# A change to a kernel

A Trainium2 kernel in Tile for eight cores. Each change is traced through the code before it is run; then its result is given, and at the end why.

## The inputs

From the reference program:

~~~python
D_MODEL = 1024
BATCH = 1
SEQ = 1024
DEPTH = 1
GMLP_WIDTH = D_MODEL
GMLP_GROUPS = 8
GMLP_GROUP_DIM = GMLP_WIDTH // GMLP_GROUPS
GMLP_CHUNK = 128
HGRN_HEADS = 8
HGRN_DK = 128
HGRN_DV = D_MODEL // HGRN_HEADS
HGRN_KEY_WIDTH = HGRN_HEADS * HGRN_DK
HGRN_VAL_WIDTH = HGRN_HEADS * HGRN_DV
HGRN_CHUNK = 64
HGRN_SCALE = HGRN_DK ** -0.5
N_BRANCHES = 2
D_FF = -(-(8 * D_MODEL) // (3 * 256)) * 256
IN_SIZES = (GMLP_WIDTH, GMLP_WIDTH, HGRN_KEY_WIDTH, HGRN_KEY_WIDTH,
            HGRN_VAL_WIDTH, HGRN_VAL_WIDTH, D_MODEL, D_MODEL)
IN_WIDTH = sum(IN_SIZES)
NORM_EPS = 1e-6
kernel_name = "gmlp_hgrn2_gated_hybrid_block"
_drawn_inputs = setup_float32
def setup_float32(seed: int = 0) -> dict:
    key = jax.random.key(0)
    ks = jax.random.split(key, 16)
    f32 = jnp.float32
    def normal(k, shape, scale):
        return jax.random.normal(k, shape, f32) * scale
    return {
        "x": normal(ks[0], (BATCH, SEQ, D_MODEL), 1.0),
        "norm_mix_g": 1.0 + normal(ks[1], (DEPTH, D_MODEL), 0.05),
        "w_in": normal(ks[2], (DEPTH, D_MODEL, IN_WIDTH), D_MODEL ** -0.5),
        "gmlp_ln_g": 1.0 + normal(ks[3], (DEPTH, GMLP_WIDTH), 0.05),
        "gmlp_ln_b": normal(ks[4], (DEPTH, GMLP_WIDTH), 0.02),
        "gmlp_w_s": normal(ks[5], (DEPTH, GMLP_GROUPS, GMLP_CHUNK, GMLP_CHUNK), GMLP_CHUNK ** -0.5),
        "gmlp_b_s": 1.0 + normal(ks[6], (DEPTH, GMLP_GROUPS, GMLP_CHUNK), 0.1),
        "hgrn_lb_table": normal(ks[7], (DEPTH + 1, HGRN_KEY_WIDTH), 0.5),
        "hgrn_norm_g": 1.0 + normal(ks[8], (DEPTH, HGRN_DV * HGRN_HEADS), 0.05),
        "w_branch_a": normal(ks[9], (DEPTH, GMLP_WIDTH, D_MODEL), GMLP_WIDTH ** -0.5),
        "w_branch_b": normal(ks[10], (DEPTH, HGRN_VAL_WIDTH, D_MODEL), HGRN_VAL_WIDTH ** -0.5),
        "w_out": normal(ks[11], (DEPTH, D_MODEL, D_MODEL), D_MODEL ** -0.5),
        "norm_ffn_g": 1.0 + normal(ks[12], (DEPTH, D_MODEL), 0.05),
        "w_gate_up": normal(ks[13], (DEPTH, D_MODEL, 2 * D_FF), D_MODEL ** -0.5),
        "w_down": normal(ks[14], (DEPTH, D_FF, D_MODEL), D_FF ** -0.5),
        "norm_final_g": 1.0 + normal(ks[15], (D_MODEL,), 0.05),
    }
def setup_float32(seed=0):
    import zlib
    import numpy as np
    out = dict(_drawn_inputs(seed))
    spreads = {}
    factors = {'gmlp_ln_g': 4.974,
     'gmlp_ln_b': 24.535,
     'hgrn_norm_g': 3.755,
     'gmlp_b_s': 2.959,
     'norm_ffn_g': 2.784}
    for name, (base, spread) in spreads.items():
        noise = np.random.default_rng([zlib.crc32(name.encode()), seed]).standard_normal(out[name].shape)
        drawn = base * np.exp(spread * noise) if base else spread * noise
        out[name] = __import__('jax').numpy.asarray(drawn.astype(out[name].dtype))
    for name, factor in factors.items():
        out[name] = (out[name] * factor).astype(out[name].dtype)
    return out
def setup_inputs():
    return {k: jnp.asarray(v).astype(jnp.bfloat16) for k, v in setup_float32(0).items()}
~~~

## The kernel

This version passes the check below. Parts that the changes do not touch are left out, as marked.

~~~python
import math
import concourse.bass as bass
import concourse.tile as tile
from concourse import mybir
from concourse.kernels.custom_comms.operand import get_peer_info
from concourse.libnrt import PhysicalAddress, logical_to_physical_core_id
F32 = mybir.dt.float32
BF16 = mybir.dt.bfloat16
ACTF = mybir.ActivationFunctionType
ALU = mybir.AluOpType
ALL = ("core_a", "core_b", "hbm")
EPS = 1e-6
S, D, P = 1024, 1024, 128
NT = S // P
KO = D // P
DFF = 2816
NB = 11
OWN_FIRST = 5
def rank_pa(arm, r):
    base = arm.logical - arm.logical % 8
    return PhysicalAddress.from_phys(logical_to_physical_core_id(base + r, arm.node_id_4), node_id=arm.node_id_4)
def input_shard_spec():
    return {
        "x": (None, ALL, None),
        "gmlp_ln_g": (None, ALL),
        "gmlp_ln_b": (None, ALL),
        "gmlp_w_s": (None, ALL, None, None),
# ... lines 28 to 35 stand in the diff
    out = outs[0]
    x = ins["x"][0]
    w_in = ins["w_in"][0].rearrange("(ko p) (j h c) -> p ko j h c", p=P, j=8, h=8)
    wa_d = ins["w_branch_a"][0].rearrange("(ko p) n -> p ko n", p=P)
    wb_d = ins["w_branch_b"][0].rearrange("(ko p) n -> p ko n", p=P)
    wo_d = ins["w_out"][0].rearrange("(ko p) n -> p ko n", p=P)
    gu_d = ins["w_gate_up"][0].rearrange("(ko p) (t m n) -> p ko t m n", p=P, t=2, m=2)
    dn_d = ins["w_down"][0].rearrange("(m j p) n -> p m j n", m=2, p=P)
    def after(inst, on):
        tc.add_manual_dep(inst.ins, on.ins.name,
                          mybir.DependencyInfo(mybir.DependencyClass.Sync, mybir.DependencyReason.DATA),
                          reason="keep the DMA queues short around exchanges")
    from contextlib import ExitStack
    with ExitStack() as es:
        cst = es.enter_context(tc.sbuf_pool(name="cst", bufs=1))
        wts = es.enter_context(tc.sbuf_pool(name="wts", bufs=1))
        big = es.enter_context(tc.sbuf_pool(name="big", bufs=1))
        pmm = es.enter_context(tc.psum_pool(name="pmm", bufs=1))
        def mm_ps(shape=(P, 512), dt=F32, name="mm"):
            return pmm.tile(list(shape), dt, name=name, tag="mm", bufs=4)
        def tp_ps(shape=(P, 1024), dt=BF16, name="tp"):
            return pmm.tile(list(shape), dt, name=name, tag="tp", bufs=2)
        def sm_ps(shape=(P, 512), dt=F32, name="sm"):
            return pmm.tile(list(shape), dt, name=name, tag="sm", bufs=2)
        def q8(shape, name):
            return big.tile(list(shape), BF16, name=name, tag="q8", bufs=6)
        wq = [q8((P, KO, 4, P), f"wq{h}") for h in range(2)]
        xTa = [q8((P, 4, 8 * P), f"xT{h}") for h in range(2)]
        XP = ((0, 1), (1, 1), (2, 1), (3, 1), (4, 2), (6, 2))
        xpc = [xTa[k0 // 4][:, k0 % 4 : k0 % 4 + n, :].rearrange("p a b -> p (a b)")
               .rearrange("p (r f) -> p r f", r=8) for k0, n in XP]
        xk = [pc.rearrange("p r (k c) -> p r k c", k=n)[:, :, e, :] for (k0, n), pc in zip(XP, xpc) for e in range(n)]
        xT_mine = cst.tile([P, KO, P], BF16, name="xTm")
# ... lines 69 to 80 left out
        cc = es1.enter_context(
            tc.collective(
                replica_groups=[list(range(8))],
                shared_outs=[xTa[0][:], xTa[1][:], st_all[:], gt_all[:], aT_all[:], oT_all[:]],
                sems=4 + len(XP),
            )
        )
        s_st, s_gt, s_a, s_o = cc.sems[0:4]
        s_x = cc.sems[4 : 4 + len(XP)]
        PARTS = [3, 2, 0, 5, 1, 4, 6, 7]
        def wslot(slot):
            return wq[slot // 4][:, :, slot % 4, :]
        def load_w(slot, pid):
            return nc.sync.dma_start(
                out=wslot(slot),
                in_=w_in[:, :, PARTS[slot], bass.ds(pid, 1), :].rearrange("p ko o c -> p ko (o c)"),
            )
        vec = cst.tile([32, P], BF16, name="vec")
        nc.vector.memset(vec[:], 0.0)
        warm = cst.tile([P, 512], BF16, name="warm")
        nc.vector.memset(warm[:], 0.0)
        vecg = cst.tile([8, P], BF16, name="vecg")
        xown = cst.tile([P, D], BF16, name="xown")
        XC = 640
        es0 = ExitStack()
        es0.enter_context(tc.manual_schedule(engines={ET.SP}))
        nc.sync.dma_start(out=xown[:, 0:XC], in_=x[:, 0:XC])
        nc.scalar.dma_start(out=xown[:, XC:D], in_=x[:, XC:D])
        dum = cst.tile([P, 1], F32, name="dum")
        nc.scalar.activation(dum[:], warm[:, 0:1], ACTF.Sqrt)
        nc.sync.dma_start(out=vecg[:], in_=ins["norm_mix_g"].rearrange("o (k c) -> (o k) c", c=P))
        for arm in tc.SwitchCoreId([ET.SP]):
            for slot in (0, 1):
# ... lines 114 to 119 stand in the diff
        nc.sync.dma_start(out=vec[16:17, :], in_=ins["gmlp_ln_g"][:, :])
        nc.sync.dma_start(out=vec[17:18, :], in_=ins["hgrn_norm_g"][:, :])
        ident = cst.tile([P, P], BF16, name="ident")
        nc.gpsimd.memset(ident[:], 0.0)
        nc.gpsimd.affine_select(out=ident[:], in_=ident[:], pattern=[[-1, P]], compare_op=ALU.not_equal,
                                fill=1.0, base=0, channel_multiplier=1)
        mhalf = cst.tile([P, NT], F32, name="mhalf")
        nc.gpsimd.memset(mhalf[:], -0.5)
        wps_ = mm_ps()
        def keep_warm(n, cols=512):
            for _ in range(n):
                nc.tensor.matmul(wps_[:, 0:cols], lhsT=warm[:, 0:P], rhs=warm[:, 0:cols], start=True, stop=True)
        def rsqrt(out_t, ms):
            n = out_t.shape[1]
            nc.gpsimd.tensor_tensor(out=out_t[:], in0=ms, in1=mhalf[:, 0:n], op=ALU.pow)
        keep_warm(5)
        gps = tp_ps((P, 8), BF16)
        nc.tensor.transpose(gps[:], vecg[:], ident[0:8, 0:8])
        g_mix = cst.tile([P, 8], F32, name="g_mix")
        ss = cst.tile([P, 2], F32, name="ss")
        sq = s1.tile([P, D], BF16, name="sq")
        nc.vector.tensor_tensor_reduce(out=sq[:, 0:XC], in0=xown[:, 0:XC], in1=xown[:, 0:XC],
                                       scale=1.0 / D, scalar=EPS, op0=ALU.mult, op1=ALU.add, accum_out=ss[:, 0:1])
        nc.scalar.activation(sq[:, XC:D], xown[:, XC:D], ACTF.Square, scale=1.0 / 32.0, accum_out=ss[:, 1:2])
        rx = cst.tile([P, 1], F32, name="rx")
        nc.scalar.activation(rx[:], ss[:, 0:1], ACTF.Sqrt, bias=ss[:, 1:2])
        nc.vector.tensor_copy(out=g_mix[:], in_=gps[:])
        nc.vector.reciprocal(out=rx[:], in_=rx[:])
        keep_warm(5, 256)
        xs = s1.tile([P, D], BF16, name="xs")
        for k0, n in ((0, 1), (1, 1), (2, 2)):
            sl = slice(k0 * P, (k0 + n) * P)
            nc.vector.tensor_scalar(out=xs[:, sl], in0=xown[:, sl], scalar1=rx[:], scalar2=None, op0=ALU.mult)
        for k0 in (4, 6):
            sl = slice(k0 * P, (k0 + 2) * P)
            nc.scalar.activation(xs[:, sl], xown[:, sl], ACTF.Copy, scale=rx[:])
        incs = []
        for i, (k0, n) in enumerate(XP):
            tp = tp_ps((P, 2, P))
            for k in range(n):
                nc.tensor.transpose(tp[:, k, :], xs[:, (k0 + k) * P : (k0 + k + 1) * P], ident[:])
            x_done = nc.vector.tensor_tensor(out=xT_mine[:, k0 : k0 + n, :], in0=tp[:, 0:n, :],
                                             in1=g_mix[:, k0 : k0 + n].unsqueeze(2).to_broadcast([P, n, P]),
                                             op=ALU.mult)
            incs.append(cc.remote_dma_broadcast_einops(
                xpc[i], xT_mine[:, k0 : k0 + n, :].rearrange("p k c -> p (k c)"),
                remote_sem=s_x[i], repeat="R p f -> S p R f"))
        ones = cst.tile([P, P], BF16, name="ones")
        x_sent = nc.gpsimd.memset(ones[:], 1.0)
        for i in range(len(XP)):
            cc.wait_inc(s_x[i], incs[i], acquire=[xpc[i]])
        vps = tp_ps((P, 32), BF16)
        nc.tensor.transpose(vps[:], vec[:], ident[0:32, 0:32])
        vt = cst.tile([P, 32], F32, name="vt")
        nc.vector.tensor_copy(out=vt[:], in_=vps[:])
        g_ffn = vt[:, 8:16]
        ln_g = vt[:, 16:17]
        loads = []
        for slot in (4, 5, 2, 3, 6, 7):
            loads.append(load_w(slot, pid))
            if len(loads) == 1:
                after(loads[0], x_sent)
        wsr = cst.tile([P, P], BF16, name="wsr")
        after(nc.sync.dma_start(out=wsr[:], in_=ins["gmlp_w_s"][0, 0]), x_sent)
        bsr = cst.tile([1, P], BF16, name="bsr")
        after(nc.sync.dma_start(out=bsr[:], in_=ins["gmlp_b_s"][0]), x_sent)
        lnb = cst.tile([P, P], BF16, name="lnb")
        after(nc.sync.dma_start(out=lnb[:], in_=ins["gmlp_ln_b"][0:1, :].to_broadcast([P, P])), x_sent)
        def load(out, in_, depth=3):
            d = nc.sync.dma_start(out=out, in_=in_)
            after(d, loads[-depth])
            loads.append(d)
            return d
        wa, wb, wo = [wts.tile([P, KO, D], BF16, name=nm) for nm in ("wa", "wb", "wo")]
# ... lines 194 to 201 stand in the diff
            t = q8((P, KO, 2, n), f"gu{j}")
            for kh in range(2):
                ks = slice(kh * 4, kh * 4 + 4)
                for tt in range(2):
                    d = load(t[:, ks, tt, :],
                             gu_d[:, ks, tt, bass.ds(par, 1), j * 256 : j * 256 + n].rearrange("p k m n -> p k (m n)"), 2 if j == 3 else 4 if j < 3 else 3)
                    if on is not None and kh == 0 and tt == 0:
                        after(d, on)
            gus.append(t)
        th = s1.tile([P, S], F32, name="th")
        uT = s1.tile([P, S], BF16, name="uT")
        gs = s1.tile([P, S], BF16, name="gs")
        vg = s1.tile([P, NT, P], BF16, name="vg")
        iv = s1.tile([P, NT, P], BF16, name="iv")
        bst = s1.tile([P, NT, 6], F32, name="bst")
        def proj_k(ps, slot, h, ks):
            for k in ks:
                nc.tensor.matmul(ps[:].rearrange("p (r c) -> p r c", r=4), lhsT=wslot(slot)[:, k, :],
                                 rhs=xk[k][:, 4 * h : 4 * h + 4, :],
                                 start=(k == 0), stop=(k == KO - 1))
        def projT(slot, h):
            ps = mm_ps()
            proj_k(ps, slot, h, range(KO))
            return ps
        def u_half(h):
            ps = projT(2, h)
            nc.scalar.activation(uT[:, h * 512 : h * 512 + 512], ps[:], ACTF.Gelu_apprx_tanh)
        def g_act(h):
            ps = projT(3, h)
            thg = s1.tile([P, 512], F32, name="thg", bufs=2)
            nc.scalar.activation(thg[:], ps[:], ACTF.Tanh, scale=0.5)
            return ps, thg
        def g_mul(h, ps, thg):
            nc.vector.scalar_tensor_tensor(out=gs[:, h * 512 : h * 512 + 512], in0=thg[:], scalar=1.0, in1=ps[:],
                                           op0=ALU.add, op1=ALU.mult)
        def rows(c2, s0):
            ps = mm_ps((P, 2, 256))
            for e in range(2):
                c = 2 * c2 + e
                for k in range(KO):
                    nc.tensor.matmul(ps[:, e, :], lhsT=xk[k][:, c, :],
                                     rhs=wq[1][:, k, s0 : s0 + 2, :],
                                     start=(k == 0), stop=(k == KO - 1))
            return ps
        def v_evac(c2, ps):
            nc.scalar.activation(vg[:, 2 * c2 : 2 * c2 + 2, :], ps[:, :, 0:128], ACTF.Gelu_apprx_tanh)
# ... lines 248 to 254 left out
        def hgrn_decay(h, lf):
            c8 = slice(h * 8, h * 8 + 8)
            nc.vector.tensor_tensor_scan(out=A[:, c8, :].rearrange("p a b -> p (a b)"),
                                         data0=rst[:].rearrange("p a b -> p (a b)"),
                                         data1=lf[:], initial=0.0, op0=ALU.mult, op1=ALU.add)
            nc.vector.tensor_tensor(out=Dm[:, c8, :], in0=A[:, c8, :],
                                    in1=A[:, c8, 31:32].to_broadcast([P, 8, 64]), op=ALU.subtract)
        def k_half(h):
            kk = s1.tile([P, 512], F32, name="kk", bufs=2)
            nc.gpsimd.tensor_scalar(out=kk[:], in0=th[:, h * 512 : h * 512 + 512], scalar1=nc1[:], scalar2=c1[:],
                                    op0=ALU.mult, op1=ALU.add)
            return kk
        def hgrn_exp(h):
            dmf = Dm[:, h * 8 : h * 8 + 8, :].rearrange("p a b -> p (a b)")
            E2 = s1.tile([P, 512], F32, name="E2", bufs=2)
            nc.scalar.activation(E2[:], dmf, ACTF.Exp, scale=-1.0)
            E1 = s1.tile([P, 512], F32, name="E1", bufs=2)
            nc.scalar.activation(E1[:], dmf, ACTF.Exp, bias=lnsc[:])
            return E1, E2
        def kq_in(h, gates, q):
            sl = slice(h * 512, (h + 1) * 512)
            kk, (E1, E2) = gates
            nc.vector.tensor_tensor(out=kin[:, sl], in0=kk[:], in1=E2[:], op=ALU.mult)
            nc.vector.tensor_tensor(out=qin[:, sl], in0=q[:], in1=E1[:], op=ALU.mult)
        def f_act(h, ps):
            nc.scalar.activation(th[:, h * 512 : h * 512 + 512], ps[:], ACTF.Tanh, scale=0.5)
        def lf_act(h):
            lf = s1.tile([P, 512], F32, name="lf", bufs=2)
            nc.scalar.activation(lf[:], th[:, h * 512 : h * 512 + 512], ACTF.Ln, scale=c1[:], bias=c0[:])
            return lf
        def k_tr(h):
            tp = tp_ps((P, 4, P))
# ... lines 287 to 290 left out
        def k_ev(h, tp):
            nc.scalar.copy(out=kT[:, h * 4 : h * 4 + 4, :], in_=tp[:])
# ... lines 293 to 295 left out
        nc.vector.tensor_scalar(out=hg05[:], in0=vt[:, 17:18], scalar1=0.5, scalar2=None, op0=ALU.mult)
# ... lines 297 to 299 left out
        nc.scalar.activation(thl[:], dl[:], ACTF.Tanh, scale=0.5)
        lb = cst.tile([P, 1], F32, name="lb")
        nc.vector.tensor_scalar(out=lb[:], in0=thl[:], scalar1=0.5, scalar2=0.5, op0=ALU.mult, op1=ALU.add)
        c1 = cst.tile([P, 1], F32, name="c1")
        nc.vector.tensor_scalar(out=c1[:], in0=lb[:], scalar1=-0.5, scalar2=0.5, op0=ALU.mult, op1=ALU.add)
        c0 = cst.tile([P, 1], F32, name="c0")
        nc.vector.tensor_add(out=c0[:], in0=lb[:], in1=c1[:])
        nc1 = cst.tile([P, 1], F32, name="nc1")
        nc.vector.tensor_scalar(out=nc1[:], in0=c1[:], scalar1=-1.0, scalar2=None, op0=ALU.mult)
        epst = cst.tile([P, 1], F32, name="epst")
        nc.vector.memset(epst[:], EPS)
# ... lines 311 to 327 left out
        f = [mm_ps() for _ in range(2)]
        q = [sm_ps() for _ in range(2)]
# ... lines 330 to 339 left out
        nc.scalar.activation(dum[:], epst[:], ACTF.Exp)
# ... lines 341 to 343 left out
        vi = [rows(0, 0)]
# ... lines 345 to 347 left out
        vi.append(rows(1, 0))
# ... lines 349 to 352 left out
        nc.scalar.activation(gl[:], gexp[:], ACTF.Exp)
        vi.append(rows(2, 0))
# ... lines 355 to 358 left out
        vi.append(rows(3, 0))
# ... lines 360 to 362 left out
        wps = tp_ps((P, P))
# ... lines 364 to 371 left out
        def p_mm(g):
            pp = [sm_ps((P, 4, P)) for _ in range(2)]
# ... lines 374 to 378 left out
        def chain(g, pp, between=()):
            between = list(between)
            for c in range(8 * g, min(8 * g + 8, 15)):
                pc = pp[c % 2][:, (c // 2) % 4, :]
                Vn = s1.tile([P, P], F32, name="V", bufs=4)
                if state[0] is None:
                    nc.vector.tensor_copy(out=Vn[:], in_=pc)
                else:
                    nc.vector.scalar_tensor_tensor(out=Vn[:], in0=state[0][:], scalar=gl[:, c - 1 : c],
                                                   in1=pc, op0=ALU.mult, op1=ALU.add)
                state[0] = Vn
                U = s1.tile([P, P], BF16, name="U", bufs=15)
                if c % 2 == 0 or c > 7:
                    nc.scalar.activation(U[:], Vn[:], ACTF.Copy, scale=gl[:, c : c + 1])
                else:
                    nc.gpsimd.tensor_scalar(out=U[:], in0=Vn[:], scalar1=gl[:, c : c + 1], scalar2=None, op0=ALU.mult)
                Us[c + 1] = U
                for _ in range(3 if c >= 12 else 0):
                    if between:
                        between.pop(0)()
        def scores(h):
            sc = mm_ps((P, 4, P))
# ... lines 401 to 405 left out
        def o_mm(h):
            ops = sm_ps((P, 4, P))
# ... lines 408 to 417 left out
            nc.scalar.activation(o2[:], ops[:].rearrange("p a b -> p (a b)"), ACTF.Square)
# ... lines 419 to 432 left out
        inc = cc.remote_dma_broadcast_einops(
            st_all[:].rearrange("p r c s -> p r (c s)"), st_mine[:].rearrange("p c s -> p (c s)"),
            remote_sem=s_st, repeat="R p c -> S p R c")
        p1 = p_mm(1)
        scores(1)
        cc.wait_inc(s_st, inc, acquire=[st_all[:]])
# ... lines 439 to 444 left out
        stv = [
            lambda: nc.vector.tensor_tensor(out=m2[:], in0=st_all[:, :, :, 0], in1=st_all[:, :, :, 0], op=ALU.mult),
            lambda: nc.vector.reduce_sum(out=mu[:], in_=st_all[:, :, :, 0].rearrange("p r c -> p c r"),
                                         axis=mybir.AxisListType.X),
            lambda: nc.vector.tensor_tensor(out=m2[:], in0=m2[:], in1=st_all[:, :, :, 1], op=ALU.add),
            lambda: nc.vector.tensor_scalar(out=mu[:], in0=mu[:], scalar1=0.125, scalar2=None, op0=ALU.mult),
            lambda: nc.vector.reduce_sum(out=ex[:], in_=m2[:].rearrange("p r c -> p c r"), axis=mybir.AxisListType.X),
            lambda: nc.vector.tensor_mul(out=mm_[:], in0=mu[:], in1=mu[:]),
            lambda: nc.vector.scalar_tensor_tensor(out=var[:], in0=ex[:], scalar=0.125, in1=mm_[:], op0=ALU.mult,
                                                   op1=ALU.subtract),
            lambda: nc.vector.tensor_scalar(out=var[:], in0=var[:], scalar1=0.0, scalar2=EPS, op0=ALU.max, op1=ALU.add),
# ... lines 456 to 458 left out
        cps = tp_ps((P, P), F32)
# ... lines 460 to 465 left out
        def gate_half(t, h, ps=None):
            ps = ps or projT(6 + t, h)
            thgt = s1.tile([P, 4, P], F32, name="thgt", bufs=2)
            nc.scalar.activation(thgt[:].rearrange("p a b -> p (a b)"), ps[:], ACTF.Tanh, scale=0.5)
            return thgt
        def gate_out(t, h, thgt):
            return nc.vector.tensor_scalar(out=gt_mine[:, 4 * h : 4 * h + 4, t * P : (t + 1) * P], in0=thgt[:],
                                           scalar1=0.5, scalar2=0.5, op0=ALU.mult, op1=ALU.add)
        gate0 = gate_half(0, 0)
        vls = []
        for b in range(NT):
            vl = s1.tile([P, P], BF16, name="vl", bufs=8)
            nc.vector.tensor_scalar(out=vl[:], in0=vg[:, b, :], scalar1=mu[:, b : b + 1], scalar2=rv[:, b : b + 1],
                                    op0=ALU.subtract, op1=ALU.mult)
# ... lines 480 to 482 left out
        nc.scalar.activation(dum[:], epst[:], ACTF.Ln)
        ps01 = mm_ps()
        for h in range(2):
            sl = slice(h * 512, (h + 1) * 512)
            mx = mm_ps((P, 4, P))
# ... lines 488 to 492 left out
            nc.vector.scalar_tensor_tensor(out=t1[:], in0=mx[:], scalar=ln_g, in1=Cc[:].to_broadcast([P, 4, P]),
                                           op0=ALU.mult, op1=ALU.add)
            a_done = nc.vector.tensor_tensor(out=aT_mine[:, h * 4 : h * 4 + 4, :],
                                             in0=t1[:], in1=uT[:, sl].rearrange("p (a b) -> p a b", a=4), op=ALU.mult)
        inc = cc.remote_dma_broadcast_einops(aT_all[:], aT_mine[:], remote_sem=s_a, rearrange="R p S c -> S p R c")
        cc.wait_inc(s_a, inc, acquire=[aT_all[:]])
        load_gu(0, a_done)
        g_mul(1, *g1)
        lts = []
        for h in range(2):
            ssb = tp_ps((P, 512), F32)
            nc.tensor.matmul(ssb[:], lhsT=ones[:], rhs=(o0, o1)[h][1][:], start=True, stop=True)
            lt = s1.tile([P, 512], F32, name="lt", tag="E1", bufs=2)
            nc.scalar.activation(lt[:], ssb[:], ACTF.Ln, scale=1.0 / P, bias=epst[:])
            lts.append(lt)
        for h in range(2):
            sl = slice(h * 512, (h + 1) * 512)
            rs = s1.tile([P, 512], F32, name="rs", tag="E2", bufs=2)
            nc.scalar.activation(rs[:], lts[h][:], ACTF.Exp, scale=-0.5)
            on = s1.tile([P, 512], F32, name="on", tag="lf", bufs=2)
            nc.vector.tensor_tensor(out=on[:], in0=(o0, o1)[h][0][:].rearrange("p a b -> p (a b)"), in1=rs[:], op=ALU.mult)
            nc.vector.scalar_tensor_tensor(out=oT_mine[:, h * 4 : h * 4 + 4, :].rearrange("p a b -> p (a b)"),
                                           in0=on[:], scalar=hg05[:], in1=gs[:, sl], op0=ALU.mult, op1=ALU.mult)
        inc = cc.remote_dma_broadcast_einops(oT_all[:], oT_mine[:], remote_sem=s_o, rearrange="R p S c -> S p R c")
        cc.wait_inc(s_o, inc, acquire=[oT_all[:]])
        gate_out(0, 0, gate0)
        for t, h in ((0, 1), (1, 0), (1, 1)):
            g_done = gate_out(t, h, gate_half(t, h, ps01 if (t, h) == (0, 1) else None))
        nc.scalar.activation(dum[:], epst[:], ACTF.Silu)
        inc = cc.remote_dma_broadcast_einops(gt_all[:], gt_mine[:], remote_sem=s_gt, rearrange="R p S c -> S p R c")
# ... lines 523 to 529 stand in the diff
        load_gu(4)
# ... lines 531 to 551 stand in the diff
                o = (4 * h + c) * P
                for r in range(8):
                    nc.tensor.matmul(ps[:, c, :], lhsT=w[:, r, o : o + P], rhs=src[:, r, :],
                                     start=(r == 0), stop=(r == 7))
# ... lines 556 to 570 stand in the diff
            nc.vector.tensor_tensor(out=ma[:], in0=pas[h][:], in1=gt_all[:, h * 4 : h * 4 + 4, 0:128], op=ALU.mult)
            mas.append(ma)
        pos = [sm_ps((P, 4, P)) for _ in range(2)]
        for h in range(2):
            mb = fp.tile([P, 4, P], F32, name="mb", bufs=2)
            nc.vector.tensor_tensor(out=mb[:], in0=pbs[h][:], in1=gt_all[:, h * 4 : h * 4 + 4, 128:256], op=ALU.mult)
            nc.vector.tensor_tensor(out=mT[:, h * 4 : h * 4 + 4, :], in0=mas[h][:], in1=mb[:], op=ALU.add)
        for kh in range(2):
            for c in range(8):
                o = pos[c // 4][:, c % 4, :]
                if kh == 0:
                    nc.tensor.matmul(o, lhsT=xown[:, c * P : (c + 1) * P], rhs=ident[:], start=(c % 4 == 0), stop=False)
                for k in range(kh * 4, kh * 4 + 4):
                    nc.tensor.matmul(o, lhsT=wo[:, k, c * P : (c + 1) * P], rhs=mT[:, k, :],
                                     start=False, stop=(k == 7 and c % 4 == 3))
        sqT = fp.tile([P, KO, P], BF16, name="sqT")
        for h in range(2):
            hs = slice(h * 4, h * 4 + 4)
# ... lines 589 to 596 stand in the diff
            for tt in range(2):
                for k in range(KO):
                    nc.tensor.matmul(ps[:, tt, sides, :], lhsT=w[:, k, tt, o : o + P], rhs=hT2[:, sides, k, :],
                                     start=(k == 0), stop=(k == KO - 1))
        def gu_evac(ps, j, sides):
            n = sides.stop - sides.start
            tg = fp.tile([P, 2, P], F32, name="tg", bufs=2)
            nc.vector.tensor_tensor(out=tg[:, 0:n], in0=ps[:, 0, sides, :], in1=r2bc[:, sides, :], op=ALU.mult)
# ... lines 605 to 614 stand in the diff
        def own_k(ks, js):
            for j in js:
                o = (j % 2) * P
                for tt in range(2):
                    for k in ks:
                        nc.tensor.matmul(early[j][:, tt, 0, :], lhsT=gus[j // 2][:, k, tt, o : o + P],
                                         rhs=hT2[:, 0, k, :], start=(k == 0 and tt == 0),
                                         stop=(k == KO - 1 and tt == 1))
        own_k(range(0, 4), range(OWN_FIRST))
        rs_ps = tp_ps((P, 1), F32)
        for k in range(KO):
            nc.tensor.matmul(rs_ps[:], lhsT=sqT[:, k, :], rhs=ones[:, 0:1], start=(k == 0), stop=(k == KO - 1))
        r2 = fp.tile([P, 1], F32, name="r2")
        nc.vector.tensor_scalar(out=r2[:], in0=rs_ps[:], scalar1=EPS, scalar2=None, op0=ALU.add)
        nc.gpsimd.tensor_tensor(out=r2[:], in0=r2[:], in1=mhalf[:, 0:1], op=ALU.pow)
        r2h = fp.tile([P, 1], BF16, name="r2h")
        nc.vector.tensor_copy(out=r2h[:], in_=r2[:])
        r2l = fp.tile([P, 1], F32, name="r2l")
        nc.vector.tensor_tensor(out=r2l[:], in0=r2[:], in1=r2h[:], op=ALU.subtract)
        diag = fp.tile([P, 2, P], BF16, name="diag")
        nc.vector.tensor_scalar(out=diag[:, 0, :], in0=ident[:], scalar1=r2[:], scalar2=None, op0=ALU.mult)
        nc.vector.tensor_scalar(out=diag[:, 1, :], in0=ident[:], scalar1=r2l[:], scalar2=None, op0=ALU.mult)
        own_k(range(4, 8), range(0, 3))
        rps = tp_ps((P, P), F32)
# ... lines 639 to 646 stand in the diff
        gu_evac(early[2], 2, own)
# ... lines 648 to 663 stand in the diff
        for j in range(OWN_FIRST, NB):
            ps = mm_ps((P, 2, 2, P))
            gu_mm(ps, j, both)
            gu_evac(ps, j, both)
            if j == OWN_FIRST:
# ... lines 669 to 784 stand in the diff
~~~

## The check

Each version is built for the chip and then run in the instruction-level simulator with its race detector on. The run must end, and the outputs must be finite and agree with the reference within bounds. A version can fail by a data race, a semaphore race, a deadlock, NaN or inf, wrong values, a read of memory that it has not written, or a refusal by the build. The simulator fills memory that was never written with NaN and refuses most reads of bytes that still belong to an earlier tile. Tile gives a tile its slot at its first write; tiles of one tag take their slots in the order in which the code first writes them, while other ready work may be reordered; a deadlock over slots is found when the kernel is built. The race detector takes semaphore waits and drains, with what follows from them, as order. Queue order serves between TensorE's matmuls and transposes, except in the row-tile case below; on another engine it does not order a compute instruction's write after an earlier compute instruction's read, whatever the distance. It also counts as data races, when nothing orders them, two engines on one PSUM bank and 32-partition quadrant, reads included; two matmuls from different row tiles of one tiling mode into one bank and quadrant; and two Pool instructions in which different Q7 cores both read or both write the same 16 partitions, the cores being counted from each operand's start partition. A wait on an engine's compute instruction covers its earlier compute instructions. Most reads of SBUF or PSUM bytes last written under another tensor's name are refused, padding included.

## Change 1, to the kernel above

~~~diff
--- before.py
+++ after.py
@@ -28,8 +28,8 @@
         "gmlp_b_s": (None, ALL, None),
         "hgrn_lb_table": (None, ALL),
         "hgrn_norm_g": (None, ALL),
-        "w_down": (None, None, "hbm"),
-        "norm_final_g": ("hbm",),
+        "w_down": (None, None, ("core_b", "hbm")),
+        "norm_final_g": (("core_b", "hbm"),),
     }
 def kernel(tc, ins, outs):
     nc = tc.nc
@@ -114,6 +114,7 @@
                 load_w(slot, arm.logical % 8)
         pid = nc.sync.partition_id()
         par = pid & 1
+        quarter = pid & 3
         es0.close()
         nc.sync.dma_start(out=vec[18:20, :], in_=ins["hgrn_lb_table"][:, :])
         nc.sync.dma_start(out=vec[8:16, :], in_=ins["norm_ffn_g"].rearrange("o (k c) -> (o k) c", c=P))
@@ -194,8 +195,8 @@
         for t, src in ((wa, wa_d), (wb, wb_d), (wo, wo_d)):
             for h in range(8):
                 load(t[:, h : h + 1, :], src[:, h : h + 1, :])
-        fing = cst.tile([P, 512], BF16, name="fing")
-        load(fing[:], ins["norm_final_g"].rearrange("(o d) -> o d", o=1).to_broadcast([P, 512]))
+        fing = cst.tile([P, 256], BF16, name="fing")
+        load(fing[:], ins["norm_final_g"].rearrange("(o d) -> o d", o=1).to_broadcast([P, 256]))
         gus = []
         def load_gu(j, on=None):
             n = 256 if j < 5 else 128
@@ -523,7 +524,7 @@
         cc.wait_inc(s_gt, inc, acquire=[gt_all[:]])
         es1.close()
         fp = es.enter_context(tc.sbuf_pool(name="fp", bufs=1, reuse_waits="tile"))
-        dn = fp.tile([P, 2 * NB, 512], BF16, name="dn")
+        dn = fp.tile([P, 2 * NB, 256], BF16, name="dn")
         load_gu(1, g_done)
         load_gu(2)
         load_gu(3)
@@ -531,21 +532,25 @@
         load_gu(5)
         hT2 = fp.tile([P, 2, KO, P], BF16, name="hT2")
         r2bc = fp.tile([P, 2, P], F32, name="r2bc")
-        ffT = fp.tile([P, 2 * NB, 2, 2, 64], BF16, name="ffT")
-        ffS = fp.tile([P, NB, 2, 2, 64], BF16, name="ffS")
-        xh = fp.tile([P, 4, 2, 2, 64], BF16, name="xh")
-        xr = fp.tile([P, 4, P], BF16, name="xr")
-        def peer_send(pairs, sem):
+        ffT = fp.tile([P, 2, 2 * NB, 4, 2, 32], BF16, name="ffT")
+        ffS = fp.tile([P, NB, 4, 2, 32], BF16, name="ffS")
+        xr = fp.tile([P, 4, 2, 4, 32], BF16, name="xr")
+        def mask_n(arm, rank):
+            return bin(get_peer_info(rank_pa(arm, rank), arm.pa).peer_dma_mask).count("1")
+        def peer_send(moves, sem):
+            due = None
             for arm in tc.SwitchCoreId([mybir.EngineType.Pool]):
                 me = arm.logical % 8
-                inf = get_peer_info(arm.pa, rank_pa(arm, me ^ 1))
-                for o, i in pairs(me):
+                for x, o, i in moves(me):
+                    inf = get_peer_info(arm.pa, rank_pa(arm, me ^ x))
                     cc.remote_dma(o, i, remote_sem=sem, pid=inf.peer_pid, routing_id=inf.peer_routing_id,
                                   dma_engine_mask=inf.peer_dma_mask)
-            got = [o for o, _ in pairs(0)]
-            cc.wait_inc(sem, 16 * len(got), acquire=got)
+                n = sum(mask_n(arm, me ^ x) for x, _, _ in moves(me))
+                assert due in (None, n)
+                due = n
+            cc.wait_inc(sem, due, acquire=[o for _, o, _ in moves(0)])
         mT = fp.tile([P, KO, P], BF16, name="mT")
-        x2b = fp.tile([P, KO, 2, 64], BF16, name="x2b")
+        x2b = fp.tile([P, KO, 4, 32], BF16, name="x2b")
         def branch(w, src, h):
             ps = mm_ps((P, 4, P))
             for c in range(4):
@@ -556,15 +561,15 @@
             return ps
         pas = [branch(wa, aT_all, h) for h in range(2)]
         pbs = [branch(wb, oT_all, h) for h in range(2)]
-        y_all = wa[:].rearrange("p (f q) d -> p f q d", f=2)
-        ss_all = fp.tile([P, 2, 4, 2, 2], F32, name="ss_all")
-        nc.gpsimd.memset(ss_all[:], 1.0)
+        y_all = wa[:].rearrange("p (f q) d -> p f q d", f=4)
+        ss_all = fp.tile([P, 4, 2, 4, 2], F32, name="ss_all")
+        nc.gpsimd.memset(ss_all[:], 0.0)
         cc = es.enter_context(tc.collective(
             replica_groups=[list(range(8))],
-            shared_outs=[hT2[:], r2bc[:], ffT[:], xr[:], wa[:], ss_all[:]], sems=9))
+            shared_outs=[hT2[:], r2bc[:], ffT[:], xr[:], wa[:], ss_all[:]], sems=11))
         s_h, s_r = cc.sems[0:2]
         s_ff = cc.sems[2:4]
-        s_y = cc.sems[4:9]
+        s_y = cc.sems[4:11]
         mas = []
         for h in range(2):
             ma = fp.tile([P, 4, P], F32, name="ma", bufs=2)
@@ -589,8 +594,8 @@
             nc.vector.tensor_tensor(out=hT2[:, 0, hs, :], in0=pos[h][:],
                                     in1=g_ffn[:, hs].unsqueeze(2).to_broadcast([P, 4, P]), op=ALU.mult)
             nc.scalar.activation(sqT[:, hs, :], pos[h][:], ACTF.Square, scale=1.0 / 32.0)
-            nc.scalar.copy(out=x2b[:, hs], in_=pos[h][:].rearrange("p c (t f) -> p c f t", f=2))
-        peer_send(lambda me: [(hT2[:, 1], hT2[:, 0])], s_h)
+            nc.scalar.copy(out=x2b[:, hs], in_=pos[h][:].rearrange("p c (t f) -> p c f t", f=4))
+        peer_send(lambda me: [(1, hT2[:, 1], hT2[:, 0])], s_h)
         def gu_mm(ps, j, sides):
             w = gus[j // 2]
             o = (j % 2) * P
@@ -605,10 +610,10 @@
             nc.scalar.activation(tg[:, 0:n], tg[:, 0:n], ACTF.Silu)
             tu = fp.tile([P, 2, P], F32, name="tu", bufs=2)
             nc.vector.tensor_tensor(out=tu[:, 0:n], in0=ps[:, 1, sides, :], in1=r2bc[:, sides, :], op=ALU.mult)
-            done = nc.vector.tensor_tensor(out=ffT[:, j, :, sides, :], in0=tu[:, 0:n].rearrange("p s (t f) -> p f s t", f=2),
-                                           in1=tg[:, 0:n].rearrange("p s (t f) -> p f s t", f=2), op=ALU.mult)
+            done = nc.vector.tensor_tensor(out=ffT[:, 0, j, :, sides, :], in0=tu[:, 0:n].rearrange("p s (t f) -> p f s t", f=4),
+                                           in1=tg[:, 0:n].rearrange("p s (t f) -> p f s t", f=4), op=ALU.mult)
             for t in range(sides.start, sides.stop):
-                nc.scalar.copy(out=ffS[:, j, :, 1 - t, :], in_=ffT[:, j, :, t, :])
+                nc.scalar.copy(out=ffS[:, j, :, 1 - t, :], in_=ffT[:, 0, j, :, t, :])
             return done
         own, peer, both = slice(0, 1), slice(1, 2), slice(0, 2)
         early = [mm_ps((P, 2, 2, P)) for _ in range(4)] + [sm_ps((P, 2, 2, P))]
@@ -639,8 +644,8 @@
         for i in range(2):
             nc.tensor.matmul(rps[:], lhsT=ones[:], rhs=diag[:, i, :], start=(i == 0), stop=(i == 1))
         nc.scalar.copy(out=r2bc[:, 0, :], in_=rps[:])
-        peer_send(lambda me: [(r2bc[:, 1], r2bc[:, 0])], s_r)
-        nc.sync.dma_start(out=xh[:, :, :, 0, :], in_=x2b[:, bass.ds(par * 4, 4)])
+        peer_send(lambda me: [(1, r2bc[:, 1], r2bc[:, 0])], s_r)
+        nc.sync.dma_start(out=xr[:, 0], in_=x2b[:, bass.ds(quarter * 2, 2)])
         own_k(range(4, 8), range(3, OWN_FIRST))
         gu_evac(early[0], 0, own)
         own_done = gu_evac(early[1], 1, own)
@@ -648,16 +653,19 @@
         gu_evac(early[3], 3, own)
         gu_evac(early[4], 4, own)
         for m in range(2):
-            for j, n in ((0, 2), (2, 2), (4, 2), (6, 2), (8, 3)):
+            for j, n in ((0, 4), (4, 4), (8, 3)):
                 d = load(dn[:, m * NB + j : m * NB + j + n, :],
                          dn_d[:, bass.ds(1 - par if m else par, 1), j : j + n, :].rearrange("p m j n -> p (m j) n"), 3)
                 if m + j == 0:
                     after(d, own_done)
         def ff_send(i, a, b):
-            rows = (lambda me: [(xr[:], x2b[:, 4 - 4 * (me & 1) : 8 - 4 * (me & 1)].rearrange("p c f t -> p c (f t)"))]) if i == 0 else (lambda me: [])
-            peer_send(lambda me: [(ffT[:, NB + a : NB + b], ffS[:, a:b])] + rows(me), s_ff[i])
-            if i == 0:
-                nc.gpsimd.tensor_copy(out=xh[:, :, :, 1, :], in_=xr[:].rearrange("p c (f t) -> p c f t", f=2))
+            def moves(me):
+                out_ = [(1, ffT[:, 0, NB + a : NB + b], ffS[:, a:b]), (2, ffT[:, 1, a:b], ffT[:, 0, a:b]),
+                        (3, ffT[:, 1, NB + a : NB + b], ffS[:, a:b])]
+                if i == 0:
+                    out_ += [(x, xr[:, x], x2b[:, 2 * ((me ^ x) & 3) : 2 * ((me ^ x) & 3) + 2]) for x in (1, 2, 3)]
+                return out_
+            peer_send(moves, s_ff[i])
         for j in range(OWN_FIRST):
             gu_mm(early[j], j, peer)
             gu_evac(early[j], j, peer)
@@ -669,116 +677,106 @@
                 ff_send(0, 0, j + 1)
         ff_send(1, OWN_FIRST + 1, NB)
         nc.scalar.activation(dum[:], epst[:], ACTF.Sqrt)
-        ym = fp.tile([P, 2, 512], BF16, name="ym")
-        ssp = fp.tile([P, 4], F32, name="ssp")
-        def down(f, acc, c, n, js=range(2 * NB)):
+        ym = fp.tile([P, 4, 256], BF16, name="ym")
+        def down(f, acc, c, n, js):
             for i in range(n // P if js[0] == 0 else 0):
-                nc.tensor.matmul(acc[:, i * P : i * P + P], lhsT=xh[:, c // P + i, f].rearrange("p s t -> p (s t)"),
+                nc.tensor.matmul(acc[:, i * P : i * P + P], lhsT=xr[:, :, c // P + i, f, :],
                                  rhs=ident[:], start=(i == 0), stop=False)
             for j in js:
-                nc.tensor.matmul(acc[:, 0:n], lhsT=ffT[:, j, f].rearrange("p s t -> p (s t)"), rhs=dn[:, j, c : c + n],
-                                 start=False, stop=(j == js[-1] == 2 * NB - 1))
+                nc.tensor.matmul(acc[:, 0:n], lhsT=ffT[:, :, j, f].rearrange("p q s t -> p q (s t)"),
+                                 rhs=dn[:, j, c : c + n], start=False, stop=(js[0] != 0 and j == js[-1]))
             return acc
         def gain(f, acc, c, n):
             nc.vector.tensor_tensor(out=ym[:, f, c : c + n], in0=acc[:, 0:n], in1=fing[:, c : c + n], op=ALU.mult)
         def sum_sq(acc, n, out_):
             sq = fp.tile([P, 256], BF16, name="sq2", bufs=2)
             nc.scalar.activation(sq[:, 0:n], acc[:, 0:n], ACTF.Square, scale=1.0 / 32.0, accum_out=out_)
-        DIES = ((0, 2), (2, 4))
-        def mask_n(arm, rank):
-            return bin(get_peer_info(rank_pa(arm, rank), arm.pa).peer_dma_mask).count("1")
+        def parts(p):
+            if p == 0:
+                return [(slice(0, 128), slice(0, 128))]
+            w = 64 if p == 2 else 32
+            return [(slice((o ^ (32 * p)), (o ^ (32 * p)) + w), slice(o, o + w)) for o in range(0, 128, w)]
+        LAST = 3
+        def sem_y(f, q, sums):
+            return s_y[f if f < LAST else (LAST + q if sums else LAST + 2 + q)]
         def to_rank0(f, order):
             for arm in tc.SwitchCoreId([mybir.EngineType.Pool]):
                 me = arm.logical % 8
-                q, p = me // 2, me % 2
+                q, p = me // 4, me % 4
                 if me != 0:
                     inf = get_peer_info(arm.pa, rank_pa(arm, 0))
-                    parts = [(slice(0, 128), slice(0, 128))] if p == 0 else [(slice(64, 128), slice(0, 64)),
-                                                                             (slice(0, 64), slice(64, 128))]
                     for piece in order:
-                        for d, o in parts:
+                        for d, o in parts(p):
                             if piece is None:
                                 mv = ss_all[d, f, q, p], ss_all[o, f, 0, 0]
                             else:
                                 c0, c1 = piece
-                                mv = y_all[d, f, q, 512 * p + c0 : 512 * p + c1], ym[o, f, c0:c1]
-                            cc.remote_dma(mv[0], mv[1], remote_sem=sem_y(f, q // 2, piece is None), pid=inf.peer_pid,
+                                mv = y_all[d, f, q, 256 * p + c0 : 256 * p + c1], ym[o, f, c0:c1]
+                            cc.remote_dma(mv[0], mv[1], remote_sem=sem_y(f, q, piece is None), pid=inf.peer_pid,
                                           routing_id=inf.peer_routing_id, dma_engine_mask=inf.peer_dma_mask)
-        def sem_y(f, die, sums):
-            return s_y[0 if f == 0 else (1 if sums else 3) + die]
         def at_rank0(f):
             for arm in tc.SwitchCoreId([mybir.EngineType.Pool]):
                 if arm.logical % 8 == 0:
                     def count(lo, hi, n):
-                        return n * sum((1 + r % 2) * mask_n(arm, r) for r in range(max(1, 2 * lo), 2 * hi))
-                    if f == 0:
-                        cc.wait_inc(s_y[0], count(0, 4, 3), acquire=[y_all[:, f], ss_all[:, f]])
+                        return n * sum(len(parts(r % 4)) * mask_n(arm, r) for r in range(lo, hi))
+                    if f < LAST:
+                        cc.wait_inc(s_y[f], count(1, 8, 2), acquire=[y_all[:, f], ss_all[:, f]])
                     else:
-                        for die, (lo, hi) in enumerate(DIES):
-                            cc.wait_inc(sem_y(f, die, True), count(lo, hi, 1), acquire=[ss_all[:, f, lo:hi]])
-                        for die, (lo, hi) in enumerate(DIES):
-                            cc.wait_inc(sem_y(f, die, False), count(lo, hi, 3), acquire=[y_all[:, f, lo:hi]])
+                        for q, (lo, hi) in enumerate(((1, 4), (4, 8))):
+                            cc.wait_inc(sem_y(f, q, True), count(lo, hi, 1), acquire=[ss_all[:, f, q]])
+                        for q, (lo, hi) in enumerate(((1, 4), (4, 8))):
+                            cc.wait_inc(sem_y(f, q, False), count(lo, hi, 2), acquire=[y_all[:, f, q]])
         def rms(f, lo, hi):
             t = fp.tile([P, 2], F32, name="rms", bufs=4)
-            nc.vector.tensor_reduce(out=t[:], in_=ss_all[:, f, lo:hi].rearrange("p q c i -> p q (c i)"), op=ALU.add,
-                                    axis=mybir.AxisListType.X)
-            nc.scalar.activation(t[:], t[:], ACTF.Sqrt, bias=epst[:])
-            return t
+            nc.vector.tensor_reduce(out=t[:, 0 : hi - lo], in_=ss_all[:, f, lo:hi].rearrange("p q c i -> p q (c i)"),
+                                    op=ALU.add, axis=mybir.AxisListType.X)
+            nc.scalar.activation(t[:, 0 : hi - lo], t[:, 0 : hi - lo], ACTF.Sqrt, bias=epst[:])
+            return t[:, 0 : hi - lo]
         def inv(t):
-            nc.vector.reciprocal(out=t[:], in_=t[:])
-        def scale(f, q, t):
-            halves = [slice(0, 512), slice(512, 1024)]
-            for c in (halves if q < 2 else [slice(0, 1024)]):
-                src = ym[:, f, c] if q == 0 and c.start == 0 else y_all[:, f, q, c]
-                by = t[:, q % 2 : q % 2 + 1]
-                if (f, q, c.start) == (1, 0, 0):
-                    nc.scalar.activation(y_all[:, f, q, c], src, ACTF.Copy, scale=by)
+            nc.vector.reciprocal(out=t, in_=t)
+        def scale(f, q, by):
+            cuts = [(0, 256), (256, 512), (512, 1024)] if q == 0 else [(0, 512), (512, 1024)]
+            for c0, c1 in cuts:
+                src = ym[:, f, c0:c1] if q == 0 and c0 == 0 else y_all[:, f, q, c0:c1]
+                if (f, q, c0) == (LAST, 0, 0):
+                    nc.scalar.activation(y_all[:, f, q, c0:c1], src, ACTF.Copy, scale=by)
                 else:
-                    nc.vector.tensor_scalar(out=y_all[:, f, q, c], in0=src, scalar1=by, scalar2=None, op0=ALU.mult)
-        FIRST, SECOND = (0, 256), (256, 512)
+                    nc.vector.tensor_scalar(out=y_all[:, f, q, c0:c1], in0=src, scalar1=by, scalar2=None, op0=ALU.mult)
         def own_ss(f, i):
             return ss_all[:, f, 0, 0, i : i + 1]
-        LATE = [NB - 1] + [NB + j for j in range(OWN_FIRST + 1, NB)]
+        LATE = [h * NB + j for h in range(2) for j in range(OWN_FIRST + 1, NB)]
         SOON = [j for j in range(2 * NB) if j not in LATE]
-        accs = [down(0, tp_ps((P, 512), F32), c, 256, SOON) for c in (0, 256)]
-        acc = down(0, accs[0], 0, 256, LATE)
-        gain(0, acc, 0, 256)
-        sum_sq(acc, 256, own_ss(0, 0))
-        acc = down(0, accs[1], 256, 256, LATE)
-        sum_sq(acc, 256, own_ss(0, 1))
-        gain(0, acc, 256, 256)
-        to_rank0(0, (FIRST, SECOND, None))
-        at_rank0(0)
-        acc = down(1, sm_ps(), 0, 256)
-        gain(1, acc, 0, 256)
-        sum_sq(acc, 256, ssp[:, 0:1])
-        rs = [rms(0, lo, hi) for lo, hi in DIES]
-        inv(rs[0])
-        scale(0, 1, rs[0])
-        acc = down(1, sm_ps(), 256, 128)
-        sum_sq(acc, 128, ssp[:, 1:2])
-        gain(1, acc, 256, 128)
-        nc.vector.tensor_tensor(out=own_ss(1, 0), in0=ssp[:, 0:1], in1=ssp[:, 1:2], op=ALU.add)
-        scale(0, 0, rs[0])
-        acc = down(1, mm_ps(), 384, 128)
-        inv(rs[1])
-        scale(0, 2, rs[1])
-        sum_sq(acc, 128, own_ss(1, 1))
-        gain(1, acc, 384, 128)
-        scale(0, 3, rs[1])
-        to_rank0(1, (FIRST, (256, 384), None, (384, 512)))
-        at_rank0(1)
-        rs = [rms(1, lo, hi) for lo, hi in DIES]
-        inv(rs[0])
-        scale(1, 1, rs[0])
-        scale(1, 0, rs[0])
-        inv(rs[1])
-        scale(1, 2, rs[1])
-        scale(1, 3, rs[1])
-        ov = out[0].rearrange("(q p f) d -> q f p d", q=4, f=2)
+        jobs = [(0, tp_ps((P, 512), F32), 0, 256), (1, tp_ps((P, 512), F32), 0, 256), (2, sm_ps(), 0, 256),
+                (3, sm_ps(), 0, 128), (3, mm_ps(), 128, 128)]
+        for f, acc, c, n in jobs:
+            down(f, acc, c, n, SOON)
+        def finish(f):
+            t = rms(f, 0, 2)
+            inv(t)
+            scale(f, 0, t[:, 0:1])
+            scale(f, 1, t[:, 1:2])
+        for f, acc, c, n in jobs:
+            down(f, acc, c, n, LATE)
+            sum_sq(acc, n, own_ss(f, 0 if c == 0 else 1))
+            gain(f, acc, c, n)
+            if f < LAST:
+                to_rank0(f, ((0, 256), None))
+                at_rank0(f)
+                if f > 0:
+                    finish(f - 1)
+            elif c == 0:
+                finish(LAST - 1)
+        to_rank0(LAST, ((0, 128), None, (128, 256)))
+        at_rank0(LAST)
+        rs = [rms(LAST, q, q + 1) for q in range(2)]
+        for q in range(2):
+            inv(rs[q])
+            scale(LAST, q, rs[q])
+        ov = out[0].rearrange("(q p f) d -> q f p d", q=2, f=4)
         with tc.manual_schedule(engines={ET.SP}):
             for arm in tc.SwitchCoreId([ET.SP]):
                 if arm.logical % 8 == 0:
-                    for f, q in ((0, 1), (0, 0), (0, 2), (0, 3), (1, 1), (1, 0), (1, 2), (1, 3)):
-                        for c in ((slice(0, 512), slice(512, 1024)) if q == 1 else (slice(0, 1024),)):
-                            nc.sync.dma_start(out=ov[q, f][:, c], in_=y_all[:, f, q, c])
+                    for f in range(4):
+                        for q in range(2):
+                            for c in ((slice(0, 512), slice(512, 1024)) if f == LAST else (slice(0, 1024),)):
+                                nc.sync.dma_start(out=ov[q, f][:, c], in_=y_all[:, f, q, c])
~~~

### Trace

1. Hunks in order.
- Shard spec: `w_down` columns and `norm_final_g` are cut over ("core_b", "hbm"), 256 columns per core.
- `quarter = pid & 3`, a new SP value.
- `fing` 512 to 256 columns; `dn` [P,22,512] to [P,22,256].
- `ffT` gains a leading 2 and four phases; `ffS` and `x2b` are re-cut; `xh` goes; `xr` becomes [P,4,2,4,32].
- `peer_send` takes (x, out, in) and computes its wait value.
- `y_all` is f=4, q=2; `ss_all` is [P,4,2,4,2], memset to 0.0; semaphores go from 9 to 11.
- `gu_evac`, the `xr[:, 0]` DMA, the `dn` loads and `ff_send` are re-cut.
- The tail is rewritten: `down`, `parts`, `sem_y`, `to_rank0`, `at_rank0`, `rms`, `scale`, `jobs`, output DMAs.

2. Space. `ffT` goes from 22·256·2 = 11264 B to 22528 B, and `dn` from 22528 B to 11264 B. `xh` (2048 B) and old `xr` (1024 B) become one 2048 B tile. `fing` loses 512 B, `ym` is unchanged, and `ss_all` grows from 128 to 256 B before padding. There is no net growth.

3. Is every row of `ffT` the right token? At core r, `ffT[:, 0, j]` holds r's half of DFF, side 0 for r and side 1 for r^1. From r^1 comes `ffS`, with sides swapped by `1 - t`, into `ffT[:, 0, NB + a : NB + b]`: side 0 is r, side 1 is r^1, with the other DFF half. From r^2 (same parity) comes `ffT[:, 0, a:b]` into `ffT[:, 1, a:b]`: sides r^2, r^3. From r^3 comes `ffS` into `ffT[:, 1, NB + a : NB + b]`: its side 0 is (r^3)^1 = r^2 and side 1 is r^3, with opposite parity. Rows (q, s, t) are therefore r, r^1, r^2, r^3 for all 22 chunks. `dn` loads `par` for m=0 and `1 - par` for m=1, which matches.

4. Residual. Sender `me` puts `x2b[:, 2*((me^x)&3) : ... + 2]` in `xr[:, x]` of me^x: the receiver's quarter, in row block x. Block 0 comes from `x2b[:, bass.ds(quarter * 2, 2)]`. Both sides have shape [P,2,4,32]. For `ALL` in the order a, b, hbm, the shard index over (core_b, hbm) is me & 3, agreeing with `quarter`.

5. Could `down` read `xr` or `ffT` before arrival? `acquire=[o for _, o, _ in moves(0)]` names the three `ffT` regions and `xr[:, 1..3]`; destinations do not depend on `me`. Send 0 covers j = 0..5 and send 1 covers 6..10. `LATE` is 6..10 and 17..21, while `SOON` is 0..5 and 11..16. SOON touches send 0 data only, and LATE the rest. Tile sees the local `xr[:, 0]` write.

6. Is the wait value right? Each move counts `mask_n(arm, me ^ x)`, the mask of sender me^x towards this core. The sender issues with `get_peer_info(arm.pa, rank_pa(arm, me ^ x))`, the same direction. For x = 1 the old constant 16 agrees with the mask count that `at_rank0` already relied on, if that mask has 16 bits. `assert due in (None, n)` would stop the build if cores differed; the mask values are not printed. All increments on an `s_ff` semaphore belong to one wait for the full sum, so no partial count meets it.

7. PSUM groups. For n=256 the first residual matmul has `start=True` on columns 0:128. The second overwrites, since its bits are clear; the Trainium skill's PSUM page says a first matmul clears the whole bank's bits in its quadrants and later ones overwrite where clear. Products then add. `SOON[0]` is 0, so residuals go in once and stop stays False. `LATE[0]` is 6, with no residual and stop at 21. Every job has its own bank: two tp, two sm, one mm. Earlier users of those tags (`rs_ps`, `rps`, `early[4]`, gate-up tiles) are evacuated before these writes without needing the new tiles, so no slot cycle forms.

8. Operand legality. `xr[:, :, c // P + i, f, :]` is [P,4,32], and `ffT[:, :, j, f]` becomes [P,2,64]: 128 stationary columns in two free dimensions. The SBUF page of the Trainium skill gives an operand a start and several step/count pairs, with partitions from dim 0 only; both fit. `gu_evac` output [P,4,n,32] matches the rearranged inputs.

9. Gathering at rank 0. Sender row block x holds core p^x, and rank 0 wants block c, so the destination is block x^p. `parts(1)`: 0→32, 32→0, 64→96, 96→64. `parts(2)`, width 64: 0→64, 64→0. `parts(3)`: 0→96 and so on. All are right. Part counts 1,4,2,4 enter `count` through `len(parts(r % 4))`. For f<3 two pieces share `s_y[f]`: 42 sends, all for one wait. For f=3, `sem_y` gives 3,4 for sums and 5,6 for data, with one and two pieces, as `count(..., 1)` and `count(..., 2)`. The used total is 2+2+7 = 11.

10. Sums of squares. For f<3 only column i=0 of each [p, i] pair is written, and i=1 must contribute nothing: `memset(ss_all[:], 0.0)` supplies that, and senders ship both columns. For f=3, c=0 fills i=0 and c=128 fills i=1. On other cores q=1 sums are zero; `bias=epst[:]` keeps the root at 1e-3, so the reciprocal is about 1000, finite against the weights left in `wa`.

11. Could `scale` collide with arrivals? Remote writes for phase f+1 land in other `y_all[:, f]` rows. `finish(f - 1)` follows `at_rank0(f - 1)` through its acquire. Columns 0:256 of q=0 come from `ym`, and no peer writes them. Pool on rank 0 waits only for peers, which never wait on rank 0 in this phase. `(q p f)` with q=2, f=4 puts row c·32+t of phase f at token 512q+128c+4t+f, matching `"p c (t f) -> p c f t"`.

12. `rms` now returns an AP; `inv`, `t[:, 0:1]` and `rs[q]` use it as one. Five `rms` tiles over four slots reuse finished ones. `ssp` and the Pool copy into `xh` have no remaining readers.

13. Weighing: no fault follows from the printed lines. The riskiest new access is the split stationary read of `ffT[:, 1]`, filled by cores me^2 and me^3; `cc.wait_inc(sem, due, acquire=...)` closes it. What remains open is the unseen mask counts behind the assert. A pass is forecast.

Verdict before the run: it passes the check (chance of passing: 77 in 100).

### Result

The version was refused by the build.

~~~text
AssertionError: matmul: the stationary operand (lhsT) lowers to [[1024, 128], [256, 4], [1, 32]], which must be a [K, M] pattern with exactly one free dimension (got 3 dims including the partition dim); slice or rearrange lhsT so its free dims merge (the compiler back end: "RHS AP can only have one free dimension")
~~~

## Trying a fix

The message says that a stationary operand lowers to [[1024, 128], [256, 4], [1, 32]]: 128 partitions and two free dims where one is allowed. The numbers belong to `xr[:, :, c // P + i, f, :]` in `down`. A row of `xr` holds 4·2·4·32 = 1024 elements and a block 256, so four runs of 32 stand 256 apart and cannot merge. Step 8 wrongly passed it. `ffT[:, :, j, f]` has the same fault: two runs of 64, 22·256 = 5632 apart; its rearrange merges only `s t`. A repair must give every stationary operand one free dimension. For the residual, `xh` returns as the merged tile, filled from contiguous arrivals as before. For `ffT`, a copy would cost much SBUF, so each run of 64 gets its own matmul into its own 64 output partitions.

~~~diff
--- before.py
+++ after.py
@@ -535,5 +535,6 @@
         ffT = fp.tile([P, 2, 2 * NB, 4, 2, 32], BF16, name="ffT")
         ffS = fp.tile([P, NB, 4, 2, 32], BF16, name="ffS")
-        xr = fp.tile([P, 4, 2, 4, 32], BF16, name="xr")
+        xh = fp.tile([P, 2, 4, 4, 32], BF16, name="xh")
+        xr = fp.tile([P, 3, 2, 4, 32], BF16, name="xr")
         def mask_n(arm, rank):
             return bin(get_peer_info(rank_pa(arm, rank), arm.pa).peer_dma_mask).count("1")
@@ -646,5 +647,5 @@
         nc.scalar.copy(out=r2bc[:, 0, :], in_=rps[:])
         peer_send(lambda me: [(1, r2bc[:, 1], r2bc[:, 0])], s_r)
-        nc.sync.dma_start(out=xr[:, 0], in_=x2b[:, bass.ds(quarter * 2, 2)])
+        nc.sync.dma_start(out=xh[:, :, :, 0, :], in_=x2b[:, bass.ds(quarter * 2, 2)])
         own_k(range(4, 8), range(3, OWN_FIRST))
         gu_evac(early[0], 0, own)
@@ -664,7 +665,10 @@
                         (3, ffT[:, 1, NB + a : NB + b], ffS[:, a:b])]
                 if i == 0:
-                    out_ += [(x, xr[:, x], x2b[:, 2 * ((me ^ x) & 3) : 2 * ((me ^ x) & 3) + 2]) for x in (1, 2, 3)]
+                    out_ += [(x, xr[:, x - 1], x2b[:, 2 * ((me ^ x) & 3) : 2 * ((me ^ x) & 3) + 2]) for x in (1, 2, 3)]
                 return out_
             peer_send(moves, s_ff[i])
+            if i == 0:
+                for x in (1, 2, 3):
+                    nc.gpsimd.tensor_copy(out=xh[:, :, :, x, :], in_=xr[:, x - 1])
         for j in range(OWN_FIRST):
             gu_mm(early[j], j, peer)
@@ -681,9 +685,11 @@
         def down(f, acc, c, n, js):
             for i in range(n // P if js[0] == 0 else 0):
-                nc.tensor.matmul(acc[:, i * P : i * P + P], lhsT=xr[:, :, c // P + i, f, :],
+                nc.tensor.matmul(acc[:, i * P : i * P + P], lhsT=xh[:, c // P + i, f].rearrange("p x t -> p (x t)"),
                                  rhs=ident[:], start=(i == 0), stop=False)
             for j in js:
-                nc.tensor.matmul(acc[:, 0:n], lhsT=ffT[:, :, j, f].rearrange("p q s t -> p q (s t)"),
-                                 rhs=dn[:, j, c : c + n], start=False, stop=(js[0] != 0 and j == js[-1]))
+                for q in range(2):
+                    nc.tensor.matmul(acc[64 * q : 64 * q + 64, 0:n],
+                                     lhsT=ffT[:, q, j, f].rearrange("p s t -> p (s t)"),
+                                     rhs=dn[:, j, c : c + n], start=False, stop=(js[0] != 0 and j == js[-1]))
             return acc
         def gain(f, acc, c, n):
~~~

Both stationary operands become single runs, of 128 and 64 elements. The residual still opens all four quadrants, so each half accumulates onto set bits. `xh` with the smaller `xr` takes 3584 B against 2048 B, 512 B above the original pair, as much as `fing` gave up. The peer_send asserts precede `down`, so they held. Open risks are the output starting at partition 64 and the tail, which the refused build never reached. A pass is somewhat more likely than not. Chance of passing: 66 in 100.

The patched version passed the check.

The pass confirms that one-run stationary operands are accepted, and that products into output partitions 0 to 63 and 64 to 127 add to the residual correctly; the patched version was not run on a chip. The patch cures the fault for the check and keeps the cut into quarters. It gives up one product matmul per chunk for two, and brings back `xh` with Pool copies. No hunk was run alone.

## Why change 1 failed

The rule comes from the message: a stationary operand is a [K, M] pattern with one free dimension. Before the change, `xh[:, c // P + i, f]` and `ffT[:, j, f]` each held both sides of a phase side by side, so `"p s t -> p (s t)"` merged them into 128 adjacent elements. The change put the four sources of `xr` in four outer blocks, and those of `ffT` in two outer blocks of two sides each, so neither view merges.

On a chip. The build refuses this version, so no program exists and nothing reaches a chip.

The trace in hindsight. Step 8 assumed that the general operand encoding, several step/count pairs, also holds for the stationary operand. The printed code hinted otherwise: `wslot(slot)[:, k, :]`, `w[:, r, o : o + P]` and the removed `xh[...]` view each have one free dimension, while a view whose free dimensions do not merge, `hT2[:, sides, k, :]` with both sides (two runs of 128, 1024 apart), stands in `rhs`.

Step 11 is also off where it says "Pool on rank 0 waits only for peers": by default `cc.wait_inc` executes nothing and holds no engine. Later accesses to the acquired buffers wait for the count.

Step 13 called the split stationary read of `ffT[:, 1]` the riskiest access but weighed only its arrival, so its "no fault follows from the printed lines" was false. The mask counts that it left open were no obstacle: the patched version was built past the assert and passed. The recounted 42 sends and the eleven semaphores hold.

To carry over. When a re-cut layout changes a matmul's `lhsT`, write its lowered steps and counts and check that the free dimensions merge into one; a multi-dimensional `rhs` is no precedent for the stationary side.
